# A change to a kernel

A Trainium2 kernel in raw Bass. Each change is traced through the code before it is run; then its result is given, and at the end why.

## The inputs

From the reference program:

~~~python
D_MODEL = 1024
BATCH = 1
SEQ = 1024
DEPTH = 1
DEC_BATCH = 8
DEC_SEQ = 8
PAST_LEN = 8192
PAGE_SIZE = 128
N_META = 16
CHUNK = 64
CONV_W = 4
GDN_HEADS = 4
GDN_DK = 128
GDN_DV = 128
SSD_HEADS = 8
SSD_P = 64
SSD_N = 128
SSD_GROUPS = 2
GDN_QK = GDN_HEADS * GDN_DK
GDN_V = GDN_HEADS * GDN_DV
SSD_INNER = SSD_HEADS * SSD_P
SSD_BC = SSD_GROUPS * SSD_N
MIX_WIDTH = GDN_V + SSD_INNER
GDN_CONV_DIM = 2 * GDN_QK + GDN_V
SSD_CONV_DIM = SSD_INNER + 2 * SSD_BC
IN_DIM = GDN_CONV_DIM + GDN_V + 2 * GDN_HEADS + SSD_INNER + SSD_CONV_DIM + SSD_HEADS
N_EGROUPS = 4
E_PER_GROUP = 8
N_EXPERTS = N_EGROUPS * E_PER_GROUP
TOP_K = 2
D_EXPERT = D_MODEL // 2
MOE_BLOCK = 128
DEEPNORM_ALPHA = (2 * DEPTH) ** 0.25
DEEPNORM_BETA = (8 * DEPTH) ** -0.25
EPS = 1e-6
kernel_name = 'hymba_gdn_ssd_hmoe_step'
~~~

The reference program's inputs, by name, type and shape:

~~~text
x_prompt: float32 [1, 1024, 1024]
x_sample: float32 [8, 8, 1024]
state_gdn: float32 [1, 8, 4, 128, 128]
state_gdn_conv: float32 [1, 8, 3, 1536]
state_ssd: float32 [1, 8, 8, 64, 128]
state_ssd_conv: float32 [1, 8, 3, 1024]
meta_tokens: float32 [16, 1024]
w_in: float32 [1, 1024, 3600]
gdn_conv_w: float32 [1, 4, 1536]
gdn_a_log: float32 [1, 4]
gdn_dt_bias: float32 [1, 4]
gdn_norm_w: float32 [1, 128]
ssd_conv_w: float32 [1, 4, 1024]
ssd_conv_b: float32 [1, 1024]
ssd_a_log: float32 [1, 8]
ssd_dt_bias: float32 [1, 8]
ssd_d: float32 [1, 8]
ssd_norm_w: float32 [1, 512]
w_out: float32 [1, 1024, 1024]
ln1_g: float32 [1, 1024]
ln1_b: float32 [1, 1024]
router_g: float32 [1, 1024, 4]
router_e: float32 [1, 1024, 32]
w1: float32 [1, 32, 1024, 512]
w3: float32 [1, 32, 1024, 512]
w2: float32 [1, 32, 512, 1024]
ln2_g: float32 [1, 1024]
ln2_b: float32 [1, 1024]
~~~

## The kernel

This version passes the check below. Parts that the changes do not touch are left out, as marked.

~~~python
from contextlib import ExitStack
import numpy as np
import concourse.bass as bass
from concourse import mybir
F32 = mybir.dt.float32
I32 = mybir.dt.int32
ALU = mybir.AluOpType
ACT = mybir.ActivationFunctionType
AX = mybir.AxisListType.X
P = 128
D = 1024
KT = D // P
# ... lines 13 to 16 left out
T = TP + TS
T0 = TS + META
NT = SEQ // P
NTT = NT + 1
# ... lines 21 to 25 left out
CT = CC + KT
# ... lines 27 to 36 left out
NS = 3
TN = T // NS
# ... lines 39 to 41 left out
ZS = ((0, T0 + 2 * P), (T0 + 2 * P, T0 + 5 * P), (T0 + 5 * P, T))
NZ = NS * (CT - C1)
# ... lines 44 to 48 left out
def n_of(t):
    return P if t else T0
def m_of(t):
    return P if t else TS
def col_of(t):
    return T0 + P * (t - 1) if t else 0
# ... lines 55 to 58 left out
def channel(n):
    return n if n < CC else CC + (n - CC + GH) % KT
# ... lines 61 to 64 left out
    same = seq[:, None] == seq[None, :]
# ... lines 66 to 89 left out
def program(nc, a):
    ctx = ExitStack()
    with ctx:
        sem_names = {}
        starts = {}
        def sem(*names):
            for n in names:
                sem_names[n] = nc.alloc_semaphore(name=n)
                starts[n] = START.get(n.rstrip("01"), START.get(n, 0))
        def next_stage():
            nc.clear_and_free_semaphores(list(sem_names.values()))
            nc.all_engine_barrier()
            sem_names.clear()
        def begin():
            for n, s_ in sem_names.items():
                if starts[n]:
                    nc.sync.sem_inc(s_, starts[n])
            nc.all_engine_barrier()
        S = sem_names
        def sb(name, shape, dt=F32):
            return ctx.enter_context(nc.sbuf_tensor("sb_" + name, shape, dt))
        mask = sb("mask", [P, 2 + LEVELS, P])
        smask = sb("smask", [T0, 6, T0])
        ident = sb("ident", [P, P])
        ones = sb("ones", [P, P])
        mhalf = sb("mhalf", [P, 8])
        phalf = sb("phalf", [P, 8])
        seqcol = sb("seqcol", [TS, SB])
        coef = sb("coef", [P, NTT, NCF])
        gdec = sb("gdec", [P, NTT, NH])
        gam = sb("gam", [P, NTT, NH])
        gend = sb("gend", [P, NT, NH])
        sgend = sb("sgend", [P, SB, NH])
        iota = sb("iota", [P, P])
        rank = sb("rank", [P, P])
        tok = sb("tok", [P, NTT])
        valid = sb("valid", [P, NTT])
        desc = sb("desc", [P, EPG])
        spare = sb("spare", [P, 1])
        rlog = sb("rlog", [P, NTT, EG + E])
        lnrow = sb("lnrow", [P, 2, D])
        hw = sb("hw", [P, KT])
        INC, GT, LV = 0, 1, 2
        arena_bytes = 184 * 1024
        arena = sb("arena", [P, arena_bytes // 4])
        class Arena:
            def __init__(self, start=0):
                self.at = start
            def __call__(self, parts, *shape):
                n = int(np.prod(shape))
                flat = arena[0:parts, self.at:self.at + n]
                self.at += n
                assert self.at <= arena_bytes // 4, (self.at * 4, shape)
                if len(shape) == 1:
                    return flat
                names = "abcd"[:len(shape)]
                return flat.rearrange(f"p ({' '.join(names)}) -> p {' '.join(names)}",
                                      **{n_: s_ for n_, s_ in zip(names, shape)})
        bank = [ctx.enter_context(nc.psum_tensor(f"bank{i}", [P, 512], F32)) for i in range(8)]
        def bc(ap, *shape):
            return ap.unsqueeze(len(shape) - 1).broadcast_to(list(shape))
        def bc1(ap, *shape):
            return ap.unsqueeze(1).broadcast_to(list(shape))
        def heads(ap):
            return ap.rearrange("p (h n) -> p h n", n=P)
        HIGH = arena_bytes // 4 - (NSLOT * KT * P + KT * T + KT * (EG + E) + SH)
        HI = Arena(HIGH)
        slot_at = HI.at
        gw = [HI(P, KT, P) for _ in range(NSLOT)]
        xw_at = HI.at
        xT = HI(P, KT, T)
        wr = HI(P, KT, EG + E)
        srow = HI(P, SH)
        A = Arena()
        NW = 2
        NV = 4
        wring = [A(P, KT, P) for _ in range(NV)]
        PADT = CW - 1 + TP
        SW = CW - 1 + SL
        raw = [A(P, PADT + SB * SW) for _ in range(NW)]
        acc = [A(P, T) for _ in range(NW)]
        sig = [A(P, T) for _ in range(NW)]
        convw = A(P, CC, CW)
        convb = A(P, CC)
        past = A(P, CC, SB, CW - 1)
        wsm = A(P, KT, 16)
# ... lines 176 to 187 stand in the diff
        def sample_part(t, off, n):
            return t[:, PADT:].rearrange("p (b s) -> p b s", b=SB)[:, :, off:off + n]
        begin()
        with nc.Block() as block:
            @block.sync
            def _(e):
                def load(n):
                    if n >= NV:
                        e.wait_ge(S["p_mm"], n - NV + 1)
                    e.dma_start(wring[n % NV], a["w_conv"][channel(n)]).then_inc(S[f"p_w{n % NV}"], 16)
                def store(n):
                    r = n % NW
                    if n < CC:
                        e.wait_ge(S["p_raw"], n + 1)
                        e.dma_start(a["o_pconv"][:, n:n + 1, :].rearrange("p c s -> p (c s)"), raw[r][:, TP:PADT]).then_inc(S[f"q_state{r}"], 16)
                        e.dma_start(a["o_sconv"][:, n:n + 1, :, :].rearrange("p c b s -> p (c b) s"), sample_part(raw[r], SL, CW - 1)).then_inc(S[f"q_state{r}"], 16)
                    e.wait_ge(S["p_silu"], n + 1)
                    ch = channel(n)
                    e.dma_start(a["d_conv"][:, :, ch:ch + 1, :].rearrange("t p c n -> p (t c) n"),
                                acc[r][:, T0:T].rearrange("p (t n) -> p t n", n=P)).then_inc(S[f"q_store{r}"], 16)
                    e.dma_start(a["d_conv0"][:, ch:ch + 1, :].rearrange("p c n -> p (c n)"), acc[r][:, 0:T0]).then_inc(S[f"q_store{r}"], 16)
                load(0)
                e.dma_start(convw, a["conv_w"]).then_inc(S["p_const"], 16)
                e.dma_start(convb, a["conv_b"]).then_inc(S["p_const"], 16)
                e.dma_start(past, a["conv_past"]).then_inc(S["p_const"], 16)
                e.dma_start(wsm, a["w_small"]).then_inc(S["p_const"], 16)
                e.dma_start(hbias, a["head_bias"]).then_inc(S["p_const"], 16)
                e.dma_start(halog, a["head_alog"]).then_inc(S["p_const"], 16)
                load(1)
                e.dma_start(mask[:], a["c_masks"]).then_inc(S["p_const"], 16)
                e.dma_start(smask[:], a["c_smasks"]).then_inc(S["p_const"], 16)
                e.dma_start(seqcol[:], a["c_seqcol"]).then_inc(S["p_const"], 16)
                e.dma_start(ident[:], a["c_ident"]).then_inc(S["p_const"], 16)
                load(2)
                load(3)
                e.dma_start(lnrow[:], a["ln_rows"][:, 0:2, :]).then_inc(S["p_later"], 16)
                e.dma_start(wr, a["w_router"]).then_inc(S["p_later"], 16)
                e.dma_start(hw[:], a["head_w"]).then_inc(S["p_later"], 16)
                e.dma_start(srow, a["ssd_d"]).then_inc(S["p_later"], 16)
                for dst, name in ((iota, "c_iota"), (tok, "c_tok"), (valid, "c_valid"), (rank, "c_before"), (desc, "c_desc"), (spare, "c_spare")):
                    e.dma_start(dst[:], a[name]).then_inc(S["p_later"], 16)
                for n in range(C1):
                    store(n)
                    if n + NV < C1:
                        load(n + NV)
                    if n < NSLOT:
                        e.dma_start(gw[n], a["w_conv"][channel(C1 + n)]).then_inc(S["p_later"], 16)
                    if n == KT:
                        e.wait_ge(S["h_rc"], 1)
                        e.dma_start(a["d_gam"], grt).then_inc(S["q_rows"], 16)
                        e.dma_start(a["d_gam0"], grt0).then_inc(S["q_rows"], 16)
                e.wait_ge(S["p_later"], 16 * (10 + NSLOT))
                e.wait_ge(S["q_rows"], 32)
                for r in range(NW):
                    e.wait_ge(S[f"q_store{r}"], 32 * (C1 // NW))
                    e.wait_ge(S[f"q_state{r}"], 32 * (CC // NW))
            @block.scalar
            def _(e):
                for k in range(KT):
                    e.dma_start(xT[:, k, :], a["xT"][:, k, :]).then_inc(S[f"p_x{k}"], 16)
                def evict(n):
                    r = n % NW
                    b0 = 3 * r
                    done = CW - 1
                    first = TN - TS
                    e.wait_ge(S["p_mm"], n + 1)
                    e.wait_ge(S["p_past"], n + 1)
                    e.activation(sample_part(raw[r], CW - 1, SL), bank[b0][:, 0:TS].rearrange("p (b s) -> p b s", b=SB), ACT.Copy)
                    e.activation(raw[r][:, done:done + first], bank[b0][:, TS:TN], ACT.Copy)
                    e.activation(raw[r][:, done + first:done + first + TN], bank[b0 + 1][:, 0:TN], ACT.Copy)
                    e.activation(raw[r][:, done + first + TN:PADT], bank[b0 + 2][:, 0:TN], ACT.Copy).then_inc(S["p_raw"], 1)
                def sigmoid(n):
                    e.wait_ge(S["p_conv"], n + 1)
                    if n >= NW:
                        e.wait_ge(S["p_silu"], n - NW + 1)
                    e.activation(sig[n % NW], acc[n % NW], ACT.Sigmoid).then_inc(S["p_sig"], 1)
                def gate(n):
                    e.wait_ge(S["p_mm"], n + 1)
                    e.wait_ge(S["p_silu"], n - NW + 1)
                    for s in range(NS):
# ... lines 268 to 273 stand in the diff
                e.wait_ge(S["h_v"], 2)
                e.activation(sp[1], sp[1], ACT.Exp, scale=-1.0).then_inc(S["h_a"], 1)
                e.activation(coef[:, :, BETA:BETA + GH], sm[:, :, 0:GH], ACT.Exp, scale=-1.0).then_inc(S["h_a"], 1)
                e.activation(sp[3], halog.unsqueeze(1).broadcast_to([P, NTT, NH]), ACT.Exp).then_inc(S["h_a"], 1)
                e.wait_ge(S["h_v"], 3)
                e.activation(sp[2], sp[4], ACT.Ln).then_inc(S["h_a"], 1)
                evict(1)
                e.wait_ge(S["h_gam"], 1)
                NA = NT * NH
                e.activation(gam[:, 1:NTT, :], bank[6][:, 0:NA].rearrange("p (t c) -> p t c", c=NH), ACT.Copy)
                e.activation(gam[0:T0, 0, :], bank[7][0:T0, 0:NH], ACT.Copy).then_inc(S["h_a"], 1)
                e.activation(coef[:, 1:NTT, EGAM:EGAM + NH], bank[6][:, 0:NA].rearrange("p (t c) -> p t c", c=NH), ACT.Exp)
                e.activation(coef[:, 1:NTT, EREV:EREV + NH], bank[6][:, NA:2 * NA].rearrange("p (t c) -> p t c", c=NH), ACT.Exp)
                e.activation(gend[:], bank[6][:, 2 * NA:3 * NA].rearrange("p (t c) -> p t c", c=NH), ACT.Exp)
                e.activation(coef[0:T0, 0, EGAM:EGAM + NH], bank[7][0:T0, 0:NH], ACT.Exp)
                e.activation(coef[0:T0, 0, EREV:EREV + NH], bank[7][0:T0, NH:2 * NH], ACT.Exp)
                e.activation(sgend[:], bank[7][:, 32:32 + SB * NH].rearrange("p (t c) -> p t c", c=NH), ACT.Exp).then_inc(S["h_a"], 1)
                sigmoid(1)
                evict(2)
                e.wait_ge(S["h_rows"], 1)
                e.activation(grt, bank[6][0:NA, 0:P], ACT.Copy)
                e.activation(grt0, bank[6][0:NH, P:P + T0], ACT.Copy).then_inc(S["h_rc"], 1)
                sigmoid(2)
                for n in range(3, CC):
                    evict(n)
                    sigmoid(n)
                for n in range(CC, C1):
# ... lines 301 to 307 stand in the diff
                        e.wait_ge(S["p_raw" if n - NW < CC else "p_silu"], n - NW + 1)
# ... lines 309 to 328 stand in the diff
                NA = NT * NH
                e.matmul(bank[6][:, 0:NA], mask[:, INC, :], gs, start=True, stop=True)
                e.matmul(bank[6][:, NA:2 * NA], mask[:, GT, :], gs, start=True, stop=True)
                e.matmul(bank[6][:, 2 * NA:3 * NA], ones[:], gs, start=True, stop=True)
                e.matmul(bank[7][0:T0, 0:NH], smask[:, INC, :], gdec[0:T0, 0, :], start=True, stop=True)
                e.matmul(bank[7][0:T0, NH:2 * NH], smask[:, GT, :], gdec[0:T0, 0, :], start=True, stop=True)
                e.matmul(bank[7][:, 32:32 + SB * NH], ones[0:TS, :], sgm.rearrange("p b c -> p (b c)"), start=True, stop=True).then_inc(S["h_gam"], 1)
                project(2)
                e.wait_ge(S["h_a"], 6)
                e.transpose(bank[6][0:NA, 0:P], gam[:, 1:NTT, :].rearrange("p t c -> p (t c)"), ident[:])
                e.transpose(bank[6][0:NH, P:P + T0], gam[0:T0, 0, :], ident[0:T0, 0:T0]).then_inc(S["h_rows"], 1)
                for n in range(3, C1):
                    project(n)
            @block.vector
            def _(e):
                e.memset(ones[:], 1.0).then_inc(S["p_ones"], 1)
                e.memset(mhalf[:], -0.5)
                e.memset(phalf[:], 0.5)
                e.memset(coef[:], 0.0)
                e.memset(gdec[:], 0.0)
# ... lines 349 to 354 stand in the diff
                    r = n % NW
                    if n >= NW:
                        e.wait_ge(S[f"q_state{r}"], 32 * (n // NW))
                    e.tensor_scalar(sample_part(raw[r], 0, CW - 1), past[:, n:n + 1, :, :].rearrange("p c b s -> p (c b) s"), 1.0, None, ALU.mult).then_inc(S["p_past"], 1)
                def conv(n):
                    r = n % NW
                    e.wait_ge(S["p_raw"], n + 1)
                    e.wait_ge(S["p_past"], n + 1)
                    if n >= NW:
                        e.wait_ge(S[f"q_store{r}"], 32 * (n // NW))
                    aP, aS = acc[r][:, TS:T], acc[r][:, 0:TS].rearrange("p (b s) -> p b s", b=SB)
                    e.tensor_scalar(aP, raw[r][:, 0:TP], convw[:, n, 0:1], convb[:, n:n + 1], ALU.mult, ALU.add)
                    e.tensor_scalar(aS, sample_part(raw[r], 0, SL), convw[:, n, 0:1], convb[:, n:n + 1], ALU.mult, ALU.add).then_inc(S["p_tap"], 1)
                    for i in range(1, CW):
                        e.wait_ge(S["p_tap"], 3 * n + i)
                        e.scalar_tensor_tensor(aP, raw[r][:, i:i + TP], convw[:, n, i:i + 1], aP, ALU.mult, ALU.add)
                        last = e.scalar_tensor_tensor(aS, sample_part(raw[r], i, SL), convw[:, n, i:i + 1], aS, ALU.mult, ALU.add)
                        last.then_inc(S["p_tap"] if i < CW - 1 else S["p_conv"], 1)
                def silu(n):
                    r = n % NW
                    e.wait_ge(S["p_sig"], n + 1)
                    e.tensor_tensor(acc[r], acc[r], sig[r], ALU.mult).then_inc(S["p_silu"], 1)
                def gate(n):
                    r = n % NW
                    e.wait_ge(S["p_sig"], n + 1)
                    e.wait_ge(S[f"q_store{r}"], 32 * (n // NW))
                    for s in range(NS):
                        last = e.tensor_tensor(acc[r][:, TN * s:TN * s + TN], bank[3 * r + s][:, 0:TN], sig[r][:, TN * s:TN * s + TN], ALU.mult)
                    last.then_inc(S["p_silu"], 1)
                history(0)
                history(1)
                conv(0)
                silu(0)
                e.wait_ge(S["h_cp"], 1)
                e.tensor_tensor(sp[0], sm[:, :, 4:16], bc1(hbias, P, NTT, NH), ALU.add).then_inc(S["h_v"], 1)
                e.wait_ge(S["h_v"], 1)
                e.scalar_tensor_tensor(sp[1], sp[0], -1.0, sp[0], ALU.mult, ALU.max).then_inc(S["h_v"], 1)
                e.wait_ge(S["h_a"], 3)
                e.tensor_scalar(sp[4], sp[1], 1.0, None, ALU.add).then_inc(S["h_v"], 1)
                e.wait_ge(S["h_a"], 4)
                d = gdec
                e.tensor_scalar(d[:], sp[4], 1.0, 1e-30, ALU.subtract, ALU.max).then_inc(S["h_v"], 1)
                e.wait_ge(S["h_v"], 4)
                e.reciprocal(d[:], d[:]).then_inc(S["h_t"], 1)
                e.wait_ge(S["h_t"], 1)
                e.tensor_tensor(sp[2], sp[2], d[:], ALU.mult).then_inc(S["h_t"], 1)
                e.tensor_scalar(sp[4], sp[4], 1.0, None, ALU.is_equal).then_inc(S["h_t"], 1)
                e.wait_ge(S["h_t"], 3)
                e.tensor_tensor(sp[2], sp[2], sp[4], ALU.add).then_inc(S["h_t"], 1)
                e.wait_ge(S["h_t"], 4)
                e.tensor_tensor(sp[2], sp[2], sp[1], ALU.mult).then_inc(S["h_t"], 1)
                e.wait_ge(S["h_t"], 5)
                e.scalar_tensor_tensor(sp[0], sp[0], 0.0, sp[2], ALU.max, ALU.add).then_inc(S["h_t"], 1)
                e.wait_ge(S["h_t"], 6)
                e.scalar_tensor_tensor(gdec[:], sp[3], -1.0, sp[0], ALU.mult, ALU.mult).then_inc(S["h_t"], 1)
                e.tensor_copy(coef[:, :, DT:DT + SH], sp[0][:, :, GH:NH]).then_inc(S["h_v"], 1)
                e.wait_ge(S["h_t"], 7)
                e.tensor_tensor(sgm, bc1(gdec[0:TS, 0, :], TS, SB, NH), bc(seqcol[:], TS, SB, NH), ALU.mult).then_inc(S["h_v"], 1)
                e.tensor_scalar(coef[:, :, BETA:BETA + GH], coef[:, :, BETA:BETA + GH], 1.0, None, ALU.add).then_inc(S["h_t"], 1)
                e.wait_ge(S["h_t"], 8)
                e.reciprocal(coef[:, :, BETA:BETA + GH], coef[:, :, BETA:BETA + GH]).then_inc(S["h_v"], 1)
                history(2)
                conv(1)
                silu(1)
                e.wait_ge(S["h_v"], 7)
                e.wait_ge(S["h_a"], 6)
                e.tensor_scalar(coef[:, :, NEG:NEG + GH], coef[:, :, EGAM:EGAM + GH], -1.0, None, ALU.mult)
                e.tensor_tensor(coef[:, :, DTE:DTE + SH], coef[:, :, DT:DT + SH], coef[:, :, EREV + GH:EREV + NH], ALU.mult).then_inc(S["h_v"], 1)
                for n in range(2, CC):
                    if n + 1 < CC:
                        history(n + 1)
                    conv(n)
                    silu(n)
                for n in range(CC, C1):
                    gate(n)
        next_stage()
        A = Arena()
        cv = [A(P, CT, P) for _ in range(2)]
        grow = A(P, NH, P)
        dm = A(P, NH, P)
# ... lines 435 to 444 left out
        at = A(P, GH, P)
# ... lines 446 to 453 left out
        on = A(P, GH, DK)
# ... lines 455 to 459 left out
        mixT = B(P, KT, P)
        res = [B(P, D) for _ in range(2)]
        x1T = B(P, KT, P)
        wo = Arena(xw_at)(P, KT, D)
# ... lines 464 to 475 left out
        assert A.at <= HIGH
        zb = [cv[1][:, CC:CT, :].rearrange("p c n -> p (c n)")[:, b * 384:(b + 1) * 384] for b in range(2)]
        YA, YB, ZA, ZB, G0, G1, D0, D1 = [bank[i][:, :] for i in range(8)]
        sem("q2", "eg", "relu", "dm", "qd", "kT_ps", "kk_ps", "qk_ps", "vT_ps", "cb_ps", "xT_ps", "bT_ps", "a0_ps",
            "ssk", "k_tok", "x_tok", "b_tok", "kse", "krc", "F", "kno", "kgn", "kd", "at", "a0", "x0", "xt0", "qkr", "qkm", "vt",
# ... lines 481 to 488 left out
        sem("z_s0", "z_s1", "z_w0", "z_w1")
        sem("l_cv0", "l_cv1", "l_gr", "l_xr0", "l_xr1", "x1_st0", "x1_st1")
        sem(*[f"ch_in{c}" for c in range(4)], *[f"ch_st{c}" for c in range(4)])
# ... lines 492 to 501 left out
        def stored(b, j):
            return 16 * sum(1 + (s % NS == 0) for s in range(b, j, 2))
# ... lines 504 to 512 left out
        with nc.Block() as block:
            @block.sync
            def _(e):
                def load_cv(t):
# ... lines 517 to 520 left out
                    n, c = n_of(t), CC if t < 2 else CT
                    src = a["d_conv0"] if t == 0 else a["d_conv"][t - 1]
                    e.dma_start(cv[b][:, 0:c, 0:n], src[:, 0:c, :]).then_inc(S[f"l_cv{b}"], 16)
                def store_gate(j):
                    n, (c0, c1), b = channel(C1 + j // NS), ZS[j % NS], j % 2
                    e.wait_ge(S["z_ev"], j + 1)
                    w = 0
                    if c0 == 0:
                        w = T0
                        e.dma_start(a["d_conv0"][:, n:n + 1, :].rearrange("p c n -> p (c n)"), zb[b][:, 0:T0]).then_inc(S[f"z_s{b}"], 16)
                    t0, t1 = (c0 + w - T0) // P, (c1 - T0) // P
                    e.dma_start(a["d_conv"][t0:t1, :, n:n + 1, :].rearrange("t p c n -> p (t c) n"),
                                zb[b][:, w:c1 - c0].rearrange("p (t n) -> p t n", n=P)).then_inc(S[f"z_s{b}"], 16)
# ... lines 534 to 536 left out
                def load_slot(m):
                    e.wait_ge(S["z_mm"], NS * (m + 1))
# ... lines 539 to 570 left out
                for j in range(6):
# ... lines 572 to 574 left out
                    if j % NS == NS - 1:
                        load_slot(j // NS)
# ... lines 577 to 595 left out
                for k in range(KT):
# ... lines 597 to 626 left out
            def _(e):
                at_gate = [0]
                def gate_part(count):
                    for _ in range(count):
                        j, k = divmod(at_gate[0], KT)
                        m, (c0, c1) = j // NS, ZS[j % NS]
                        if k == 0:
                            if m >= NSLOT and j % NS == 0:
# ... lines 635 to 637 left out
                        mm = e.matmul((D0, D1)[j % 2][:, 0:c1 - c0], gw[m % NSLOT][:, k, :], xT[:, k, c0:c1], start=(k == 0), stop=(k == KT - 1))
                        if k == KT - 1:
                            mm.then_inc(S["z_mm"], 1)
                        at_gate[0] += 1
                def prep_a(i):
                    n, c = n_of(i), cv[i % 2]
                    e.wait_ge(S[f"l_cv{i % 2}"], uses(i))
                    for h in range(GH):
                        last = e.transpose(YA[0:n, h * P:(h + 1) * P], c[:, 4 + h, 0:n], ident[:])
# ... lines 647 to 650 left out
                def prep_b(i):
                    n, c = n_of(i), cv[i % 2]
# ... lines 653 to 655 left out
                    for h in range(GH):
                        last = e.transpose(ZB[0:n, h * P:(h + 1) * P], c[:, 8 + h, 0:n], ident[:])
# ... lines 658 to 669 left out
                def prep_c(i):
                    n, c = n_of(i), cv[i % 2]
# ... lines 672 to 675 left out
                    for h in range(GH):
                        last = e.transpose(bank_of(i, "x")[0:n, h * P:(h + 1) * P], c[:, 12 + h, 0:n], ident[:])
# ... lines 678 to 683 left out
                    for g in range(SG):
                        last = e.transpose(G0[0:n, g * P:(g + 1) * P], c[:, 16 + g, 0:n], ident[:])
                    last.then_inc(S["bT_ps"], 1)
                def prep_d(i):
                    n = n_of(i)
                    e.wait_ge(S["a0"], i + 1)
                    for h in range(GH):
                        last = e.transpose(YB[0:n, h * P:h * P + n], bt[0][0:n, h, 0:n], ident[0:n, 0:n])
                    last.then_inc(S["a0_ps"], 1)
                def wt_product(p):
                    n = n_of(p)
# ... lines 695 to 721 left out
                def level_y(i, level):
                    n, cnt = n_of(i), lv(i, level)
# ... lines 724 to 729 left out
                    if level >= 2:
                        for bY, bZ, h0, s in HALF:
                            for q in range(2):
                                last = e.transpose(bZ[0:n, q * P:q * P + n], X[0:n, h0 + q, 0:n], ident[0:n, 0:n])
                            last.then_inc(S[f"lv_t{s}"], 1)
                def level_z(i, level):
                    n, cnt = n_of(i), lv(i, level)
# ... lines 737 to 757 left out
                def ssd_inner(i):
                    n, m = n_of(i), m_of(i)
# ... lines 760 to 766 left out
                def ssd_gate(i):
# ... lines 768 to 770 left out
                    for k in range(4):
                        last = e.transpose(G0[0:m, k * P:(k + 1) * P], cv[i % 2][:, 24 + k, 0:m], ident[:])
                    last.then_inc(S["sz_ps"], 1)
                def ssd_update(i):
# ... lines 775 to 777 left out
                    n = n_of(i)
# ... lines 779 to 781 left out
                def x1_transpose(r, half):
# ... lines 783 to 788 left out
                    for q in range(4):
                        k = 4 * half + q
                        last = e.transpose(D0[:, q * P:q * P + m], res[r % 2][0:m, k * P:(k + 1) * P], ident[0:m, 0:m])
                    last.then_inc(S[f"x{s}_ps"], 1)
                def router(r):
                    m = m_of(r)
                    e.wait_ge(S["xb"], r + 1)
                    for k in range(KT):
                        last = e.matmul(D0[0:m, 0:EG + E], x1T[:, k, 0:m], wr[:, k, :], start=(k == 0), stop=(k == KT - 1))
                    last.then_inc(S["lg_ps"], 1)
                def mix_transpose(p):
                    m = m_of(p)
                    e.wait_ge(S["on"], p + 1)
                    for k in range(4):
                        e.transpose(G0[:, k * P:k * P + m], on[0:m, k, :], ident[0:m, 0:m])
                    e.wait_ge(S["yn"], p + 1)
                    for k in range(4):
                        last = e.transpose(G1[:, k * P:k * P + m], yn[0:m, k * P:(k + 1) * P], ident[0:m, 0:m])
                    last.then_inc(S["mx_ps"], 1)
                def out_project(p, lo, hi):
                    m = m_of(p)
                    for j in range(lo, hi):
                        half, k = j // KT, j % KT
                        if j == 0:
                            e.wait_ge(S["mixo"], p + 1)
                            e.wait_ge(S["mixy"], p + 1)
                            if p == 0:
                                e.wait_ge(S["l_wo"], 16 * KT)
                            if p >= 1:
                                e.wait_ge(S["rlog"], p)
                        last = e.matmul((D0, D1)[half][0:m, :], mixT[:, k, 0:m], wo[:, k, half * 512:(half + 1) * 512],
                                        start=(k == 0), stop=(k == KT - 1))
                        if k == KT - 1:
                            last.then_inc(S[f"out{half}_ps"], 1)
                def sample_ssd():
# ... lines 824 to 833 left out
                    for c in range(4):
                        last = e.transpose(G0[0:TS, c * P:(c + 1) * P], rh[:, c, :], ident[:])
# ... lines 836 to 850 left out
                def sample_gdn():
# ... lines 852 to 863 left out
                    for h in range(GH):
                        e.matmul(G1[0:T0, h * P:(h + 1) * P], XT[0:T0, h, 0:T0], vt[0][0:T0, h, :], start=True, stop=False)
                        last = e.matmul(G1[0:T0, h * P:(h + 1) * P], rs[:, h, 1, :], ident[:], start=False, stop=True)
# ... lines 867 to 870 left out
                    for h in range(GH):
                        e.matmul(G0[0:TS, h * P:(h + 1) * P], rs[:, h, 0, 0:TS], ident[:], start=True, stop=False)
# ... lines 873 to 910 left out
                assert at_gate[0] == NZ * KT
# ... lines 912 to 982 left out
            def _(e):
                def square(i):
# ... lines 985 to 987 left out
                    n = n_of(i)
                    e.activation(q2[:, :, 0:n], cv[i % 2][:, 0:GH, 0:n], ACT.Square).then_inc(S["q2"], 1)
                def gap(i, lo, hi):
                    n = n_of(i)
                    if lo == 0:
                        e.wait_ge(S["l_gr"], 16 * (i + 1))
                        if i:
                            e.wait_ge(S["at"], i)
# ... lines 996 to 1001 left out
                def decay(i):
                    n = n_of(i)
# ... lines 1004 to 1008 left out
                def keys(i):
                    n = n_of(i)
# ... lines 1011 to 1019 left out
                    e.activation(k_tok[0:n].rearrange("p h d -> p (h d)"), YA[0:n, :], ACT.Copy).then_inc(S["k_tok"], 1)
                def wt_copy(p):
                    n = n_of(p)
                    e.wait_ge(S["wt_ps"], p + 1)
                    e.activation(qw[:, 1, :, 0:n], heads(G0)[:, :, 0:n], ACT.Copy).then_inc(S["wt"], 1)
                def gate_sigmoid(j):
                    c0, c1 = ZS[j % NS]
# ... lines 1027 to 1029 left out
                    e.activation(zb[j % 2][:, 0:c1 - c0], (D0, D1)[j % 2][:, 0:c1 - c0], ACT.Sigmoid).then_inc(S["z_sg"], 1)
                def tokens(i):
                    n = n_of(i)
# ... lines 1033 to 1035 left out
                    e.activation(x_tok[0:n].rearrange("p h d -> p (h d)"), bank_of(i, "x")[0:n, :], ACT.Copy).then_inc(S["x_tok"], 1)
# ... lines 1037 to 1041 left out
                    e.activation(b_tok[0:n].rearrange("p g d -> p (g d)"), G0[0:n, 0:256], ACT.Copy).then_inc(S["b_tok"], 1)
# ... lines 1043 to 1050 left out
                def o_normal(p):
# ... lines 1052 to 1055 left out
                    for h in range(GH):
                        last = e.activation(on[0:m, h, :], bank_of(p, "o")[0:m, h * P:(h + 1) * P], ACT.Copy, scale=og[0:m, h:h + 1])
                    last.then_inc(S["on"], 1)
                def level_y(i, level):
                    n, cnt = n_of(i), lv(i, level)
                    for bY, bZ, h0, s in HALF:
                        e.wait_ge(S[f"lv_y{s}"], cnt)
                        e.activation(ys[0:n, h0:h0 + 2, 0:n], heads(bY)[0:n, 0:2, 0:n], ACT.Copy).then_inc(S[f"lv_ys{s}"], 1)
                def level_t(i, level):
                    n, cnt = n_of(i), lt(i, level)
                    for bY, bZ, h0, s in HALF:
                        e.wait_ge(S[f"lv_t{s}"], cnt)
                        e.activation(XT[0:n, h0:h0 + 2, 0:n], heads(bZ)[0:n, 0:2, 0:n], ACT.Copy).then_inc(S[f"lv_xt{s}"], 1)
# ... lines 1069 to 1076 left out
                def y_normal(i):
# ... lines 1078 to 1081 left out
                    for g in range(SG):
                        last = e.activation(yn[0:m, g * 256:(g + 1) * 256], y[0:m, g * 256:(g + 1) * 256], ACT.Copy, scale=ypw[0:m, g:g + 1])
                    last.then_inc(S["yn"], 1)
                def x1_copy(r, half):
# ... lines 1086 to 1091 left out
                    e.activation(x1T[:, 4 * half:4 * half + 4, 0:m], heads(D0)[:, :, 0:m], ACT.Copy).then_inc(S[f"x{s}"], 1)
                def mix_y(p):
# ... lines 1094 to 1097 left out
                    for k in range(4):
                        last = e.activation(mixT[:, 4 + k, 0:m], G1[:, k * P:k * P + m], ACT.Copy, scale=hw[:, 4 + k:5 + k])
# ... lines 1100 to 1115 left out
                e.activation(rh.rearrange("p c s -> p (c s)"), G1[:, 0:GH * TS], ACT.Copy).then_inc(S["rh"], 1)
# ... lines 1117 to 1125 left out
                e.activation(rs.rearrange("p h t s -> p (h t) s")[:, :, 0:TS], G0.rearrange("p (a s) -> p a s", s=TS), ACT.Copy).then_inc(S["rs"], 1)
# ... lines 1127 to 1182 left out
            def _(e):
# ... lines 1184 to 1216 left out
                def scales(i):
                    n = n_of(i)
# ... lines 1219 to 1226 left out
                def lower(i):
                    n = n_of(i)
# ... lines 1229 to 1233 left out
                    for h in range(GH):
                        last = e.scalar_tensor_tensor(at[0:n, h, 0:n], YB[0:n, h * P:h * P + n], F[i % 2][0:n, h:h + 1], dm[0:n, h, 0:n], ALU.mult, ALU.mult)
                    last.then_inc(S["at"], 1)
                    e.wait_ge(S["at"], i + 1)
                    if i:
                        e.wait_ge(S["lv_yb"], lv(i - 1, levels_of(i - 1)))
                    e.tensor_tensor(bt[0][0:n, :, 0:n], at[0:n, :, 0:n], bc1(mk(i)[0:n, LV, 0:n], n, GH, n), ALU.mult).then_inc(S["a0"], 1)
                def begin_x(i):
                    n = n_of(i)
                    idn = bc1(ident[0:n, 0:n], n, 2, n)
# ... lines 1244 to 1246 left out
                def begin_xt(i):
                    n = n_of(i)
                    idn = bc1(ident[0:n, 0:n], n, GH, n)
# ... lines 1250 to 1252 left out
                def scores_a(i):
                    n = n_of(i)
# ... lines 1255 to 1258 left out
                def scores_b(i):
                    n = n_of(i)
# ... lines 1261 to 1263 left out
                def values(i):
                    n = n_of(i)
# ... lines 1266 to 1268 left out
                def gate_mul(j):
                    c0, c1 = ZS[j % NS]
                    n, z = channel(C1 + j // NS) - CC, zb[j % 2][:, 0:c1 - c0]
                    e.wait_ge(S["z_sg"], j + 1)
                    bk = (D0, D1)[j % 2][:, 0:c1 - c0]
# ... lines 1274 to 1277 left out
                def cb_mask(i):
                    n, bk = n_of(i), bank_of(i, "cb")
# ... lines 1280 to 1285 left out
                def cb_decay(i):
                    n = n_of(i)
# ... lines 1288 to 1294 left out
                def u_scale(p):
                    n = n_of(p)
# ... lines 1297 to 1320 left out
                def q_recip(i):
                    m = n_of(i)
                    e.wait_ge(S["qse"], i + 1)
                    e.reciprocal(qrc[i % 2][0:m], qse[0:m]).then_inc(S["qrc"], 1)
                def level_x(i, level):
                    n, cnt = n_of(i), lv(i, level)
# ... lines 1327 to 1374 left out
                def sample_state(c, hs):
                    bk = ((YA, YB), (ZA, ZB))[c % 2]
                    e.wait_ge(S["ss_ps"], hs + c + 1)
                    e.wait_ge(S["ss_dec"], hs + c + 1)
# ... lines 1379 to 1504 left out
            def _(e):
                def k_norm(i):
                    n = n_of(i)
# ... lines 1508 to 1511 left out
                def keys(i):
                    n = n_of(i)
# ... lines 1514 to 1518 left out
                def level_mask(i, level):
                    n = n_of(i)
                    if level == 1:
                        e.wait_ge(S["at"], i + 1)
# ... lines 1523 to 1529 left out
                    e.tensor_tensor(bt[level % 2][0:n, :, 0:n], at[0:n, :, 0:n], bc1(mk(i)[0:n, LV + level, 0:n], n, GH, n), ALU.mult).then_inc(S["lv_bt"], 1)
                def inputs(i):
                    n = n_of(i)
# ... lines 1533 to 1540 left out
                def direct(i):
                    n = n_of(i)
                    e.wait_ge(S["xdte"], i + 1)
                    e.tensor_tensor(x_tok[0:n], x_tok[0:n], bc(srow[0:n], n, SH, SP_), ALU.mult).then_inc(S["xd"], 1)
                def q_norm(i):
                    n = n_of(i)
# ... lines 1547 to 1550 left out
                def q_decay(i):
                    n = n_of(i)
# ... lines 1553 to 1623 left out
        A = Arena()
        w13 = [A(P, KT, 2 * P) for _ in range(4)]
# ... lines 1626 to 1635 left out
        row = [A(P, E) for _ in range(5)]
# ... lines 1637 to 1648 left out
        sem("r_in", "r_w", "r_v", "r_sub", "r_exp", "r_pe")
# ... lines 1650 to 1764 left out
        A = Arena()
        w13 = [A(P, KT, 2 * P) for _ in range(4)]
# ... lines 1767 to 1769 left out
        xgT = A(P, KT, BLK)
# ... lines 1771 to 1777 left out
        sem("w13a", "w13b", "w13c", "w13d", "w2a", "w2b", "w2e", "e_idx", "e_x", "e_xT_ps", "e_xT", "e_up", "e_th", "e_s", "e_hm", "e_hT_ps", "e_hT", "e_out", "e_ev", "e_eo", "e_og", "e_st", "e_go", "e_clr")
# ... lines 1779 to 1783 left out
        with nc.Block() as block:
# ... lines 1785 to 1820 left out
            def _(e):
                last = last_block(e)
                def gather(index):
                    e.wait_ge(S["e_go"], 1)
                    e.wait_ge(S["e_idx"], index)
# ... lines 1826 to 1842 left out
            def _(e):
                last = last_block(e)
                def x_transpose(n, first=False):
# ... lines 1846 to 1848 left out
                    for k in range(KT):
                        mm = e.transpose(bank[3 + k // 4][:, (k % 4) * BLK:(k % 4 + 1) * BLK], xg[0:BLK, k * P:(k + 1) * P], ident[0:BLK, 0:BLK])
                    mm.then_inc(S["e_xT_ps"], 1)
                def up(n):
                    e.wait_ge(S["w13d"], 16 * n + 16)
                    for r in range(NR):
                        e.wait_ge(S["w13" + "abc"[r]], 16 * n + 16)
                        for k in range(KT):
                            for j in range(4):
                                g = group_of(j, r)
                                mm = e.matmul(bank[r][j * CG:(j + 1) * CG, 0:2 * P], xgT[:, k, g * CG:(g + 1) * CG], w13[quarter_of(j, r)][:, k, :], start=(k == 0), stop=(k == KT - 1))
                        mm.then_inc(S["e_up"], 1)
                def h_transpose(n):
                    e.wait_ge(S["e_hm"], 3 * n + 3)
                    e.wait_ge(S["e_hT"], n + 1)
                    for r in range(NR):
                        mm = e.transpose(bank[5][:, r * P:(r + 1) * P], hm[:, r, :], ident[:])
# ... lines 1866 to 1897 left out
            def _(e):
                last = last_block(e)
                def x_copy(n, first=False):
# ... lines 1901 to 1903 left out
                    for s in range(2):
                        copy = e.activation(xgT[:, 4 * s:4 * s + 4, :].rearrange("p k n -> p (k n)"), bank[3 + s][:, 0:4 * BLK], ACT.Copy)
# ... lines 1906 to 1912 left out
                def h_copy(n):
                    e.wait_ge(S["e_hT_ps"], n + 1)
                    e.wait_ge(S["e_out"], 3 * n + 1)
                    e.activation(hT.rearrange("p k n -> p (k n)"), bank[5][:, 0:NR * P], ACT.Copy).then_inc(S["e_hT"], 1)
                def evict(n):
                    e.wait_ge(S["e_st"], 16 * n + 16)
                    e.wait_ge(S["e_og"], n + 1)
                    for r in range(NR):
                        e.wait_ge(S["e_out"], 3 * n + (r + 2))
                        out = bank[6 + r % 2]
                        e.activation(eo[0:BLK, r * 256:(r + 1) * 256], out[0:BLK, 0:256], ACT.Copy)
                        copy = e.activation(eo[r * CG:(r + 1) * CG, 768:1024], out[BLK:P, 0:256], ACT.Copy)
# ... lines 1925 to 1971 left out
        A = Arena()
# ... lines 1973 to 1976 left out
        sem("c_go", "c_st", "c_mv", "c_mve", "c_rstd", "c_nmr", "c_xn", "c_g", "c_yp", "c_yv", "c_out")
        sem(*[f"c_in{t:02d}_" for t in range(NTT)])
# ... lines 1979 to 2052 left out
def layouts(i):
# ... lines 2054 to 2065 left out
    out = {
        "xT": kp(x.T), "xr": np.concatenate([x[0:TS], x[T0:]], 0),
        "w_conv": wc.reshape(KT, P, CT, P).transpose(2, 1, 0, 3),
# ... lines 2069 to 2074 left out
        "head_w": np.concatenate([np.tile(f["gdn_norm_w"][0], GH), f["ssd_norm_w"][0]]).reshape(KT, P).T,
# ... lines 2076 to 2079 left out
        "w13": np.stack([f["w1"][0], f["w3"][0]], 2).reshape(E, KT, P, 2, 4, P).transpose(0, 4, 2, 1, 3, 5).reshape(E, 4, P, KT * 2 * P),
# ... lines 2081 to 2105 left out
~~~

## The check

Each version is built for the chip and then run in the instruction-level simulator with its race detector on. The run must end, and the outputs must be finite and agree with the reference within bounds. A version can fail by a data race, a semaphore race, a deadlock, NaN or inf, wrong values, a read of memory that it has not written, or a refusal by the build. The simulator fills memory that was never written with NaN and refuses most reads of bytes that still belong to an earlier tile.

## Change 1, to the kernel above

~~~diff
--- before.py
+++ after.py
@@ -176,12 +176,13 @@
         hbias = A(P, NH)
         halog = A(P, NH)
         sm = A(P, NTT, 16)
+        hs = A(P, 3 * P)
         sp = [A(P, NTT, NH) for _ in range(5)]
         sgm = A(TS, SB, NH)
         grt = A(NT * NH, P)
         grt0 = A(NH, T0)
         assert A.at <= HIGH
-        sem("p_const", "p_tap", "p_ones", "h_mm", "h_cp", "h_v", "h_t", "h_a", "h_gam", "h_rows", "h_rc", "q_rows", "p_later",
+        sem("p_const", "p_tap", "p_ones", "h_row", "h_hs", "h_mm", "h_cp", "h_v", "h_t", "h_a", "h_gam", "h_rows", "h_rc", "q_rows", "p_later",
             "p_mm", "p_raw", "p_past", "p_conv", "p_sig", "p_silu")
         sem(*[f"p_x{k}" for k in range(KT)], *[f"p_w{v}" for v in range(NV)])
         sem(*[f"{n}{r}" for n in ("q_store", "q_state") for r in range(NW)])
@@ -268,6 +269,8 @@
                         last = e.activation(sig[n % NW][:, TN * s:TN * s + TN], bank[3 * (n % NW) + s][:, 0:TN], ACT.Sigmoid)
                     last.then_inc(S["p_sig"], 1)
                 evict(0)
+                e.wait_ge(S["h_row"], 1)
+                e.activation(hs[0:80], bank[6][0:80, 0:3 * P], ACT.Copy).then_inc(S["h_hs"], 1)
                 sigmoid(0)
                 e.wait_ge(S["h_mm"], 1)
                 e.activation(sm[:], bank[7][:, 0:NTT * 16].rearrange("p (t c) -> p t c", c=16), ACT.Copy).then_inc(S["h_cp"], 1)
@@ -301,7 +304,7 @@
                     gate(n)
             @block.tensor
             def _(e):
-                def project(n):
+                def project(n, between=None):
                     r = n % NW
                     e.wait_ge(S[f"p_w{n % NV}"], 16 * (n // NV) + 16)
                     if n >= NW:
@@ -309,20 +312,31 @@
                     for k in range(KT):
                         if n == 0:
                             e.wait_ge(S[f"p_x{k}"], 16)
+                        if between and k == 2:
+                            between()
                         for s in range(NS):
                             last = e.matmul(bank[3 * r + s][:, 0:TN], wring[n % NV][:, k, :], xT[:, k, TN * s:TN * s + TN],
                                             start=(k == 0), stop=(k == KT - 1))
                     last.then_inc(S["p_mm"], 1)
+                def heads_rows():
+                    e.wait_ge(S["p_const"], 16 * 10)
+                    e.wait_ge(S["p_ones"], 2)
+                    for k in range(KT):
+                        for s, (c0, c1) in enumerate(ZS):
+                            last = e.matmul(bank[6][32 * s:32 * s + 16, 0:c1 - c0], wsm[:, k, :], xT[:, k, c0:c1],
+                                            start=(k == 0), stop=(k == KT - 1))
+                    last.then_inc(S["h_row"], 1)
+                def heads_tokens():
+                    e.wait_ge(S["h_hs"], 1)
+                    for t in range(NTT):
+                        n, c = n_of(t), col_of(t)
+                        s = [c < c1 for _, c1 in ZS].index(True)
+                        at, c = 32 * s, c - ZS[s][0]
+                        last = e.transpose(bank[7][0:n, 16 * t:16 * t + 16], hs[at:at + 16, c:c + n], ident[at:at + 16, at:at + 16])
+                    last.then_inc(S["h_mm"], 1)
                 project(0)
-                e.wait_ge(S["p_const"], 16 * 10)
-                e.wait_ge(S["p_ones"], 2)
-                for t in range(NTT):
-                    n, c0 = n_of(t), col_of(t)
-                    for k in range(KT):
-                        last = e.matmul(bank[7][0:n, 16 * t:16 * t + 16], xT[:, k, c0:c0 + n], wsm[:, k, :],
-                                        start=(k == 0), stop=(k == KT - 1))
-                last.then_inc(S["h_mm"], 1)
-                project(1)
+                heads_rows()
+                project(1, heads_tokens)
                 e.wait_ge(S["h_v"], 6)
                 e.wait_ge(S["h_cp"], 1)
                 gs = gdec[:, 1:NTT, :].rearrange("p t c -> p (t c)")
@@ -349,6 +363,7 @@
                 e.memset(rlog[:], 0.0)
                 e.memset(raw[0][:, 0:CW - 1], 0.0)
                 e.memset(raw[1][:, 0:CW - 1], 0.0)
+                e.memset(bank[6][:], 0.0)
                 e.memset(bank[7][:], 0.0).then_inc(S["p_ones"], 1)
                 e.wait_ge(S["p_const"], 16 * 10)
                 def history(n):
~~~

### Trace

1. Hunks in order.
 - Allocation: new `hs = A(P, 3 * P)`, and semaphores `h_row` and `h_hs`.
 - Scalar: after `evict(0)`, wait `h_row` 1, copy `bank[6][0:80, 0:384]` to `hs[0:80]`, increment `h_hs`.
 - Tensor: `project` gains `between`, called at k == 2. The token-major products into bank 7 are replaced by `heads_rows` (bank 6, partitions 0, 32 and 64) and `heads_tokens` (transposes into bank 7).
 - Vector: a memset of bank 6 before that of bank 7.

2. Sizes. TS = 8·8 = 64, META = 16, T0 = 80, T = 1040 + 64 = 1104, NTT = 9, TN = 368. `ZS` is (0,336), (336,720), (720,1104), with widths 336, 384 and 384. Each fits one 512-column fp32 bank, and `hs` has 384 columns.

3. Space. The lower arena holds wring 4096, raw 2·1131, acc 2208, sig 2208, then 708 words for convw through wsm (with CC = 20). hbias, halog and sm add 168, `hs` 384, and sp through grt0 844. That is about 12,900 words. The high part takes 9128 plus 1024 per slot out of 47104. NSLOT is left out, but gate channels number 8 at most, so `assert A.at <= HIGH` has ample room.

4. Names. Is `hs`, `at` or `h_row` confused with another name? `at` is local to `heads_tokens`; `sample_state(c, hs)` has its own parameter. `h_row` and `h_rows` are distinct keys. `START` is left out; a missing entry gives 0.

5. Are the operands of `heads_rows` right? Stationary `wsm[:, k, :]` is [128,16] and moving `xT[:, k, c0:c1]` is [128, up to 384], so the output is [16, width], matching `bank[6][32*s:32*s+16, 0:c1-c0]`. Output partitions 0, 32 and 64 are column tile starts. `wsm` is covered by `p_const` 160, which counts all ten DMAs, `ident` included. Every slice of `xT` was waited for in `project(0)`.

6. Three accumulation groups are open at once in bank 6. Does one `start=True` wipe another's bits? The Trainium skill (PSUM) puts the zero region at bank × written 32-partition quadrants, and says groups in different quadrants of one bank are independent. s = 0, 1, 2 write quadrants 0, 1, 2. At k = 0 each clears its own quadrant; at k = 1 through 7 each adds there. Different column tiles may also share a bank, so nothing is lost.

7. The copy reads 80 partitions × 384 columns. Matmuls fill rows 0–15 (336 columns), 32–47 and 64–79. Rows 16–31, 48–63 and columns 336–383 of rows 0–15 come only from `e.memset(bank[6][:], 0.0)`. Clearing bits does not clear data, so they stay 0. The memset precedes the bank 7 memset on the in-order vector queue; the latter carries the second `p_ones` increment, which `heads_rows` waits for. The scalar engine follows through `h_row`. No NaN is read.

8. Does `h_row` cover all products? It is on k = 7, s = 2, the last matmul; matmuls complete in program order. While the scalar engine reads bank 6, the tensor engine writes banks 3, 4 and 5 in `project(1)` and then waits for `h_hs`. The next bank 6 write, the INC product, lies behind that wait.

9. `heads_tokens` by hand.
 - t = 0: n = 80, c = 0, s = 0.
 - t = 2: c = 208, s = 0, range 208–335.
 - t = 3: c = 336; 336 < 336 is false, so s = 1 and c = 0, at = 32.
 - t = 5: c = 592 becomes 256–383.
 - t = 6: 720 gives s = 2, c = 0, at = 64.
 - t = 8: 976 becomes 256–383.
 Input [16, n] and `ident[at:at+16, at:at+16]` start on the same partition and give [n,16] fp32, as `sm` expects. Rows 80–127 of t = 0 keep the bank 7 memset zeros.

10. Transposes with K = 16 start at rows 0, 32 and 64, and all write bank 7. Can t = 2 (row tile 0) overlap t = 3 (row tile 32)? The skill warns that different row tiles may not write one bank at the same time, and that four or more fp32 columns raise a collision; here there are 16. No semaphore stands between t = 2 and t = 3, nor between t = 5 and t = 6. The matmuls complete in order, but that does not exclude overlap. Columns are disjoint, so data order is not at issue, only the bank. This remains open: on silicon it is a hazard, and whether the simulator's detector models two tensor writes on one queue this way is not shown.

11. Does inserting these at k == 2 disturb `project(1)`? Its groups are in banks 3, 4 and 5; the transposes set and clear bits only in bank 7. k = 2 through 7 resume adding. Each later call reloads its own weights, `wring` against `hs`.

12. Deadlock? Scalar: `evict(0)` needs `p_mm` 1 and `p_past` 1; the latter comes from `history(0)` after `p_const`. It then needs `h_row`, which follows `project(0)` and depends on nothing from scalar. Tensor waits for `h_hs`, produced before `sigmoid(0)`. Vector `conv(0)` needs `p_raw` 1, already incremented by `evict(0)`. Then `h_mm` follows `h_hs`. No cycle exists.

13. The waits removed from the tensor body (`p_const` 160, `p_ones` 2) reappear in `heads_rows`. `h_mm` still gets a single increment, now after the last transpose. `sm` is read from bank 7 after it. The later gam products into bank 7 wait for `h_cp`. Each new semaphore has one increment and one waiter.

14. Values. The product is the transpose of the old one with the same k order, and an fp32 transpose by identity adds no coarse rounding. Results should stay within bounds.

15. Weighing. Ordering, coverage of unwritten PSUM, indices and accumulation bits all close. The riskiest new read is `bank[6][0:80, 0:3 * P]`, closed by the bank 6 memset before the `p_ones` increment. The residual risk is the row-tile bank sharing of step 10, which would be reported as a bank conflict. The forecast is a pass, with that as the main alternative.

Verdict before the run: it passes the check (chance of passing: 76 in 100).

### Result

The version failed with a data race.

~~~text
PsumBankConflict: PSUM bank conflict (core 0): PE WRITE(bank7) and the earlier PE WRITE(bank7) both use PSUM bank 7, partitions 0-31, and nothing orders them: the earlier instruction is PE instruction #57 and engine PE is only synchronized with PE instructions through #48. PSUM collision: two Tensor Engine matmuls from different row tiles (stationary operands at SBUF partitions 0 and 32, tiling mode 32x128) write the same PSUM bank quadrant (partitions 0-127 and 0-127) without ordering. The PE array runs different row tiles of one tiling mode concurrently; on trn2 this is NRT error 1004 (PSUM_COLLISION) at 4 or more fp32 columns per matmul and silently wrong sums at 1-2 columns.
Prior Instruction I-553 :  PE Matmult out=[dt.float32@bank7_set+32:[[512, 128], [1, 16]]] in=[dt.float32@sb_ident_set:[[128, 16], [1, 16]], dt.float32@sb_arena_set+11858:[[47104, 16], [1, 128]]] start_tensor_calc=True stop_tensor_calc=True is_transpose=True tile_size=(32, 128) tile_position=(0, 0) 
Current Instruction I-554 :  PE Matmult out=[dt.float32@bank7_set+48:[[512, 128], [1, 16]]] in=[dt.float32@sb_ident_set+4128:[[128, 16], [1, 16]], dt.float32@sb_arena_set+1518978:[[47104, 16], [1, 128]]] start_tensor_calc=True stop_tensor_calc=True is_transpose=True tile_size=(32, 128) tile_position=(32, 0) 
~~~

## Trying a fix

Step 10 found this: I-553 (`bank7_set+32`, t = 2, tile_position (0, 0)) and I-554 (`+48`, t = 3, (32, 0)) meet in bank 7. A repair needs a completion wait at each row-tile change, including t = 5 to t = 6.

~~~diff
--- before.py
+++ after.py
@@ -183,5 +183,5 @@
         grt0 = A(NH, T0)
         assert A.at <= HIGH
-        sem("p_const", "p_tap", "p_ones", "h_row", "h_hs", "h_mm", "h_cp", "h_v", "h_t", "h_a", "h_gam", "h_rows", "h_rc", "q_rows", "p_later",
+        sem("p_const", "p_tap", "p_ones", "h_row", "h_hs", "h_tile", "h_mm", "h_cp", "h_v", "h_t", "h_a", "h_gam", "h_rows", "h_rc", "q_rows", "p_later",
             "p_mm", "p_raw", "p_past", "p_conv", "p_sig", "p_silu")
         sem(*[f"p_x{k}" for k in range(KT)], *[f"p_w{v}" for v in range(NV)])
@@ -332,4 +332,7 @@
                         n, c = n_of(t), col_of(t)
                         s = [c < c1 for _, c1 in ZS].index(True)
+                        if s and c == ZS[s][0]:
+                            last.then_inc(S["h_tile"], 1)
+                            e.wait_ge(S["h_tile"], s)
                         at, c = 32 * s, c - ZS[s][0]
                         last = e.transpose(bank[7][0:n, 16 * t:16 * t + 16], hs[at:at + 16, c:c + n], ident[at:at + 16, at:at + 16])
~~~

At c = 336 and c = 720 the preceding transpose increments `h_tile`, and the tensor engine waits for 1, then 2, before using the next row tile. The second increment follows the first wait, so the counts cannot race, and neither wait depends on another engine. Later bank 7 products already follow `h_cp`. The remaining risk is a fault further on that this error hid, such as a mismatch in values; that seems small. Chance of passing: 88 in 100.

The patched version passed the check.

The run confirms that ordering both row-tile changes ends the conflict, though it does not test the t = 5 to t = 6 wait alone, and the patched version was not run on a chip. The waits cure the fault and give up the overlap of transposes across row tiles. "A repair needs a completion wait" is too narrow: separate banks, or one row tile for all nine reads, would also do.

## Why change 1 failed

The rule that decides is in the Trainium skill (PSUM): different row tiles may not write one bank quadrant at the same time, and software has to order them. Before the change the products that `sm` takes from bank 7 contracted over all 128 partitions of `xT` and `wsm`, so each began at row tile 0 and no two row tiles could meet there. A chip can meet the fault too: the skill reports error 1004 from 4 fp32 columns per matmul on, and here there are 16. This kernel was not run on one.

The trace in hindsight. Step 10 found the exact pair and the second change of row tile, then left it open: "whether the simulator's detector models two tensor writes on one queue this way is not shown". Step 15 then said that ordering closes, which is false for these two pairs, ranked the sharing as residual and forecast a pass. What was assumed is that one queue might spare the pair. The Trainium skill (TensorE, packing) shows row tiles running together with starts about 4 ns apart although matmuls start and end in program order. With `at = 32 * s`, a common `bank[7]`, and no wait inside the loop, the printed code was enough.

Step 6 is sound: those products use all 128 rows and differ in column tile, not in row tile. Step 12 is wrong that `h_row` depends on nothing from scalar, because `project(0)` waits for the `p_x` loads that the scalar queue issues; they are issued before `evict(0)`, so there is still no cycle. The `hs` base summed from step 3, 11,650 words, agrees with the message's 11858 = 11650 + 208. The t = 5 to t = 6 pair has the same fault by the rule, though the message does not reach it.

To carry over. When a change makes matmuls or transposes of small K read from different row-tile starts, check that no two of one tiling mode with different starts write the same PSUM bank quadrant without a completion wait or an explicit drain between them; queue order and disjoint columns do not order them.
